# Transformer blocks with linear attention, mixture of experts and two streams

A Trainium2 kernel in Tile, and a series of changes to it. Each change is traced through the code, then its result is given.

The kernel runs transformer layers over 256 tokens; most weights stream in on the sync queue and are split into high and low float32r parts, and each product with them is three matmuls accumulated in PSUM. Activations live in 512-column units of one SBUF tag, `u`, with 53 slots, each given at a unit's first write. In `moe`, `experts(0, ...)` serves the first 128 tokens of each expert, and a second call with `base` = P runs inside `tc.If(n > P)` when an expert has more. That block is scheduled as one unit: nothing outside is interleaved with it, it starts only when enough slots are free for its body, and its body is planned around the tiles that the body names. The copies at its end name `cx` and `h`, which live across the block.

## The inputs

The reference program's inputs, by name, type and shape:

~~~text
x: float32 [1, 256, 1024]
attn_norm: float32 [2, 1024]
ffn_norm: float32 [2, 1024]
kv_norm: float32 [1024]
final_norm: float32 [1024]
gla_w_in: float32 [1, 1024, 3088]
gla_w_gate_up: float32 [1, 16, 512]
gla_b_gate: float32 [1, 512]
gla_head_norm: float32 [1, 256]
gla_w_out: float32 [1, 1024, 1024]
sb_w_kv: float32 [1024, 2048]
sb_w_q: float32 [1, 1024, 1024]
sb_w_out: float32 [1, 1024, 1024]
ffn_w_gate: float32 [1, 1024, 2816]
ffn_w_up: float32 [1, 1024, 2816]
ffn_w_down: float32 [1, 2816, 1024]
moe_w_router: float32 [1, 1024, 8]
moe_w_gate: float32 [1, 8, 1024, 3584]
moe_w_up: float32 [1, 8, 1024, 3584]
moe_w_down: float32 [1, 8, 3584, 1024]
c_2: float32 [1, 1024]
ctx_2: float32 [1, 256, 1024]
c_ctx_2: float32 [1024]
ada_w_2: float32 [2, 1024, 6144]
ada_b_2: float32 [2, 6144]
norm1_g_2: float32 [2, 1024]
norm2_g_2: float32 [2, 1024]
ab_w_in_2: float32 [1, 1024, 3088]
a_ln_g_2: float32 [1, 512]
a_ln_b_2: float32 [1, 512]
a_ws_2: float32 [1, 4, 128, 128]
a_bs_2: float32 [1, 4, 128]
b_conv_w_2: float32 [1, 3, 1536]
b_a_log_2: float32 [1, 2, 4]
b_dt_bias_2: float32 [1, 2, 4]
b_norm_g_2: float32 [1, 128]
ab_w_out_2: float32 [1, 1024, 1024]
mla_w_in_2: float32 [1, 1024, 704]
mla_q_norm_g_2: float32 [1, 384]
mla_kv_norm_g_2: float32 [1, 256]
mla_w_uq_2: float32 [1, 384, 1536]
mla_w_ukv_2: float32 [1, 256, 2048]
mla_w_out_2: float32 [1, 1024, 1024]
ffn_w_up_2: float32 [2, 1024, 5632]
ffn_conv_w_2: float32 [2, 3, 5632]
ffn_w_down_2: float32 [2, 2816, 1024]
final_g_2: float32 [1024]
~~~

## The kernel

This version passes the check below. Parts that the changes do not touch are left out, as marked.

~~~python
from contextlib import ExitStack
import numpy as np
import concourse.bass as bass
import concourse.tile as tile
from concourse import mybir
F32 = mybir.dt.float32
F32R = mybir.dt.float32r
BF16 = mybir.dt.bfloat16
I32 = mybir.dt.int32
U32 = mybir.dt.uint32
AF = mybir.ActivationFunctionType
ALU = mybir.AluOpType
AX = mybir.AxisListType
PSUM = bass.MemoryType.PSUM
DRAM = bass.MemoryType.DRAM
P = 128
D = 1024
KD = D // P
T = 256
EPS = 1e-6
FFN = 2816
FT = FFN // P
EDIM = 3584
NE = 8
CH = 2048
SUB = 1024
RAWB, HIB = 4, 4
# ... lines 28 to 47 left out
CONSTS, COFF = _consts()
def _late():
# ... lines 50 to 63 left out
    col = np.tile(np.arange(64, dtype=f), T // 64)
# ... lines 65 to 69 left out
LATE = _late()
COLS = [
# ... lines 72 to 77 left out
    def add(name, v):
        nonlocal o
        off[name] = (o, v.shape[1])
        o += v.shape[1]
        parts.append(v)
# ... lines 83 to 88 left out
def pack_wide(inp):
    ln_g = np.broadcast_to(inp["a_ln_g_2"].reshape(1, 512), (P, 512))
    ln_b = np.broadcast_to(inp["a_ln_b_2"].reshape(1, 512), (P, 512))
    bs = np.broadcast_to(inp["a_bs_2"].reshape(1, 512), (P, 512))
    ws = inp["a_ws_2"][0].transpose(2, 0, 1).reshape(P, 512)
    return np.ascontiguousarray(np.concatenate([ln_g, ln_b, bs, ws], axis=1))
def pack_gate(inp):
    return np.ascontiguousarray(np.concatenate([inp["gla_w_gate_up"][0], inp["gla_b_gate"]], axis=0))
def fm(x):
    return np.ascontiguousarray(x.reshape(x.shape[0], -1, P).transpose(2, 1, 0))
WEIGHT_NAMES = (
# ... lines 100 to 103 left out
PAR_COLS = sum(n for _, n in COLS) + KD * NE + 16
class Weights:
    def __init__(self):
        self.at, self.items, self.size = {}, [], 0
    def chunk(self, name, lead, k0, kc, cols):
        key = (name, lead, k0, kc, tuple(cols))
        if key not in self.at:
            n = kc * sum(b - a for a, b in cols)
            self.at[key] = (self.size, n)
            self.items.append(key)
            self.size += P * n
        return self.at[key]
# ... lines 116 to 129 left out
    def __init__(self, K, nk, w, dt=F32, name="f"):
        self.w, self.nk = w, nk
        self.u = [K.unit(dt, name) for _ in range((nk * w + 511) // 512)]
    def __call__(self, k, a=0, b=None):
        u, o = divmod(k * self.w, 512)
        return self.u[u][:, o + a:o + (self.w if b is None else b)]
class Kern:
    def __init__(self, ctx, tc, wts, a, units=53):
        self.ctx, self.tc, self.nc, self.a, self.wts = ctx, tc, tc.nc, a, wts
        nc = self.nc
        self.cp = ctx.enter_context(tc.tile_pool(name="cp", bufs=1))
        self.wp = ctx.enter_context(tc.tile_pool(name="wp", bufs=2))
        self.tp = ctx.enter_context(tc.tile_pool(name="tp", bufs=6))
        self.up = ctx.enter_context(tc.tile_pool(name="up", bufs=units))
        self.dp = ctx.enter_context(tc.tile_pool(name="dp", bufs=1, space=DRAM))
        self.pm = ctx.enter_context(tc.tile_pool(name="pm", bufs=4, space=PSUM))
        self.px = ctx.enter_context(tc.tile_pool(name="px", bufs=4, space=PSUM))
# ... lines 147 to 149 left out
        cst = self.cp.tile([P, CONSTS.shape[1]], F32, name="cst")
        par = self.cp.tile([P, PAR_COLS], F32, name="par")
# ... lines 152 to 158 left out
        self.ones = self.cp.tile([P, P], F32, name="ones")
        nc.vector.memset(self.ones, 1.0)
    def consts(self):
        nc, a = self.nc, self.a
        nc.scalar.dma_start(self.par, a["par"])
        nc.scalar.dma_start(self.cst, a["cst"])
        self.wr = self.pc["wr"]
        w = self.wr.rearrange("p (k e) -> p k e", k=KD)
        nc.vector.tensor_mul(w, w, self.pc["ffn_norm"][:, 8:16, None].to_broadcast([P, KD, NE]))
    def nm(self, s):
        self.n += 1
        return f"{s}_{self.n}"
    def unit(self, dt=F32, name="u"):
        return self.up.tile([P, 512], dt, name=self.nm(name), tag="u")
    def tmp(self, w=512, dt=F32, tag="t", bufs=None):
        return self.tp.tile([P, w], dt, name=self.nm(tag), tag=tag, bufs=bufs)
    def small(self, w):
        return self.tp.tile([P, 16], F32, name=self.nm("sm"), tag="sm", bufs=16)[:, :w]
    def psm(self):
        return self.pm.tile([P, 512], F32, name=self.nm("mm"), tag="mm")
    def psx(self):
        return self.px.tile([P, 512], F32, name=self.nm("ax"), tag="ax")
    def mm(self, out, lhsT, rhs, start=True, stop=True):
        self.nc.tensor.matmul(out, lhsT, rhs, start=start, stop=stop)
    def mm3(self, out, lh, ll, rh, rl, start, stop):
        self.mm(out, lh, rh, start=start, stop=False)
        self.mm(out, lh, rl, start=False, stop=False)
        self.mm(out, ll, rh, start=False, stop=stop)
    def raw(self, name, lead, k0, kc, cols):
        o, n = self.wts.chunk(name, lead, k0, kc, cols)
        src = self.a["wts"][o:o + P * n].rearrange("(p n) -> p n", p=P)
        raw = self.wp.tile([P, CH], F32, name=self.nm("raw"), tag="raw", bufs=RAWB)
        self.nc.sync.dma_start(raw[:, :n], src)
        step = n // kc * max(1, SUB * kc // n)
        return [raw[:, i:min(i + step, n)] for i in range(0, n, step)]
    def weights(self, name, lead, k0, kc, cols, background=True):
        c = sum(b - a for a, b in cols)
        wh, wl = [], []
        for raw in self.raw(name, lead, k0, kc, cols):
            w = raw.shape[1]
            hi = self.wp.tile([P, SUB], F32R, name=self.nm("whi"), tag="whi", bufs=HIB)[:, :w]
            lo = self.wp.tile([P, SUB], F32R, name=self.nm("wlo"), tag="wlo", bufs=HIB)[:, :w]
            self.split(hi, lo, raw)
            wh += [hi[:, i:i + c] for i in range(0, w, c)]
            wl += [lo[:, i:i + c] for i in range(0, w, c)]
        if background and self.bg is not None:
            self.bg_step()
        return wh, wl
    def bg_step(self):
        self.bg_credit += self.bg_rate
        while self.bg is not None and self.bg_credit >= 1.0:
            self.bg_credit -= 1.0
            if next(self.bg, None) is None:
                self.bg = None
    def bg_finish(self):
        if self.bg is not None:
            for _ in self.bg:
                pass
            self.bg = None
    def split(self, hi, lo, src):
        self.nc.scalar.activation(hi, src, AF.Copy)
        self.nc.vector.tensor_sub(lo, src, hi.bitcast(F32))
    def lin_w(self, w, K, c0, ncol, rhs, N, evict, cw=256, m0=0, k_off=0, parts=1):
        kc = max(1, min(K, CH // cw))
        for c in range(0, ncol, cw):
            cc = min(cw, ncol - c)
            ms = [(m, min(P, cc - m)) for m in range(0, cc, P)]
            pss = [self.psm() for _ in ms]
            for k0 in range(0, K, kc):
                kn = min(kc, K - k0)
                wh, wl = self.weights(*w, k_off + k0, kn, [(c0 + c, c0 + c + cc)])
                for q in range(parts):
                    ns = slice(q * N // parts, (q + 1) * N // parts)
                    for ps, (m, mw) in zip(pss, ms):
                        for k in range(kn):
                            rh, rl = rhs(k0 + k)
                            self.mm3(ps[:mw, ns], wh[k][:, m:m + mw], wl[k][:, m:m + mw], rh[:, ns], rl[:, ns],
                                     k0 + k == 0 and q == 0, k0 + k == K - 1 and q == parts - 1)
            for ps, (m, mw) in zip(pss, ms):
                evict(m0, ps[:mw, :N])
                m0 += 1
    def lin_x(self, w, K, c0, ncol, lhs, tiles, evict):
        for c in range(0, ncol, 512):
            pss = [self.psm() for _ in range(tiles)]
            for k0 in range(0, K, 4):
                kn = min(4, K - k0)
                wh, wl = self.weights(*w, k0, kn, [(c0 + c, c0 + c + 512)])
                for t in range(tiles):
                    for k in range(kn):
                        lh, ll = lhs(k0 + k, t)
                        self.mm(pss[t], lh, wh[k], start=k0 + k == 0, stop=False)
                        self.mm(pss[t], ll, wh[k], start=False, stop=False)
                        self.mm(pss[t], lh, wl[k], start=False, stop=k0 + k == K - 1)
            for t in range(tiles):
                evict(t, c, pss[t])
    def sums(self, groups, w):
        n = len(groups)
        ps = self.psx()
        for g, xs in enumerate(groups):
            for i, x in enumerate(xs):
                sq = self.tmp()[:, :w]
                self.nc.scalar.activation(sq, x, AF.Square)
                for t in range(w // P):
                    self.mm(ps[:, t * n + g:t * n + g + 1], sq[:, t * P:(t + 1) * P], self.ones[:, 0:1],
                            start=g == 0 and i == 0 and t == 0,
                            stop=g == n - 1 and i == len(xs) - 1 and t == w // P - 1)
        return ps[:, :n * (w // P)]
    def square(self, x, gain=None):
        nc = self.nc
        sq = [self.tmp() for _ in x.u]
        for i, (q, u) in enumerate(zip(sq, x.u)):
            if gain is None:
                nc.scalar.activation(q, u, AF.Square)
            else:
                for j in range(2):
                    cs = slice(j * T, j * T + T)
                    nc.scalar.activation(q[:, cs], u[:, cs], AF.Square, scale=gain[:, 2 * i + j:2 * i + j + 1])
            if i > 0:
                nc.vector.tensor_add(sq[0], sq[0], q)
        nc.vector.tensor_add(sq[0][:, :T], sq[0][:, :T], sq[0][:, T:])
        return sq[0][:, :T]
    def stream_sums(self, squares):
        n = len(squares)
        with self.tc.high_priority(offset=self.hp):
            ps = self.psx()
            for s, square in enumerate(squares):
                sq = square()
                for t in range(2):
                    c = 2 * s + t
                    self.mm(ps[:, c:c + 1], sq[:, t * P:(t + 1) * P], self.ones[:, 0:1],
                            start=c == 0, stop=c == 2 * n - 1)
        return ps[:, :2 * n]
    def stream_rstd(self, xs):
        with self.tc.high_priority(offset=self.hp):
            return self.rsqrt(self.stream_sums([lambda x=x: self.square(x) for x in xs]), D, EPS)
    def stream_rows(self, rs, s=0):
        with self.tc.high_priority(offset=self.hp):
            return self.rows(rs[:, 2 * s:2 * s + 2], 1, T, 0)
    def rsqrt(self, src, n, bias):
        nc = self.nc
        w = src.shape[1]
        v, y, t = self.small(w), self.small(w), self.small(w)
        if isinstance(bias, float):
            nc.vector.tensor_scalar(v, src, 1.0 / n, bias, op0=ALU.mult, op1=ALU.add)
        else:
            nc.vector.scalar_tensor_tensor(v, src, 1.0 / n, bias, op0=ALU.mult, op1=ALU.add)
        nc.vector.tensor_scalar(y.bitcast(I32), v.bitcast(I32), -0.5, float(0x5F3759DF), op0=ALU.mult, op1=ALU.add)
        nc.vector.tensor_scalar(v, v, -0.5, None, op0=ALU.mult)
        for _ in range(3):
            if w <= 2:
                for c in range(w):
                    nc.vector.scalar_tensor_tensor(t[:, c:c + 1], y[:, c:c + 1], v[:, c:c + 1], y[:, c:c + 1],
                                                   op0=ALU.mult, op1=ALU.mult)
            else:
                nc.vector.tensor_mul(t, y, y)
                nc.vector.tensor_mul(t, t, v)
            nc.vector.scalar_tensor_tensor(y, t, 1.5, y, op0=ALU.add, op1=ALU.mult)
        return y
    def row(self, out, col, mat):
        self.mm(out, col.to_broadcast([P, P]), mat)
    def rows(self, rs, n, w, g):
        ps = self.psx()
        for t in range(w // P):
            self.row(ps[:, t * P:(t + 1) * P], rs[:, t * n + g:t * n + g + 1], self.ident)
        return ps[:, :w]
    def norm(self, xs, n, w, outs, rs=None):
        if rs is None:
            rs = self.rows(self.rsqrt(self.sums([xs], w), n, EPS), 1, w, 0)
        for k, x in enumerate(xs):
            for out in outs:
                self.norm_block(k, x, rs, w, *out)
    def norm_block(self, k, x, rs, w, g, sh, hi, lo, full):
        nc = self.nc
        t = full(k) if full else self.tmp()[:, :w]
        nc.vector.scalar_tensor_tensor(t, x, g(k), rs, op0=ALU.mult, op1=ALU.mult)
        if hi is None:
            return
        if sh is None:
            self.split(hi(k), lo(k), t)
        else:
            nc.scalar.activation(hi(k), t, AF.Identity, bias=sh(k))
            nc.vector.scalar_tensor_tensor(lo(k), t, sh(k), hi(k).bitcast(F32), op0=ALU.add, op1=ALU.subtract)
    def stream_norm(self, x, outs):
        self.norm([x(k) for k in range(KD)], D, T,
                  [(lambda k, g=g: g[:, k:k + 1], None, h, l, f) for g, h, l, f in outs], rs=self.stream_rows(self.stream_rstd([x])))
    def norm1(self, x, gain):
        dst = (FMT(self, KD, T, F32R, "h"), FMT(self, KD, T, F32R, "l"))
        self.stream_norm(x, [(gain, *dst, None)])
        return dst
    def norm_mod(self, streams, l, i):
        N = T * len(streams)
        h = FMT(self, KD, N, F32R, "h"), FMT(self, KD, N, F32R, "l")
        rs = self.stream_rstd([x for x, _, _ in streams])
        rs = [self.stream_rows(rs, i) for i in range(len(streams))]
        for k in range(KD):
            for (x, s, o), r in zip(streams, rs):
                self.mod_block(h, k, x, s, o, l, i, r, self.gain[l][:, s, i, :])
        return h
    def mod_block(self, h, k, x, s, o, l, i, rows, gain):
        self.norm_block(k, x(k), rows, T, lambda k: gain[:, k:k + 1], lambda k: self.m(l, s, 3 * i)[:, k:k + 1],
                        lambda k: h[0](k, o, o + T), lambda k: h[1](k, o, o + T), None)
    def block2_context(self):
        cx = self.load("cx")
        h = FMT(self, KD, 2 * T, F32R, "h"), FMT(self, KD, 2 * T, F32R, "l")
        rows = self.stream_rows(self.stream_rstd([cx]))
        for k in range(KD):
            self.mod_block(h, k, cx, 1, 0, 0, 0, rows, self.gain[0][:, 1, 0, :])
        self.cx, self.h = cx, h
    def block2_latent(self, x):
        nc = self.nc
        g1, g12 = self.pc["final_norm"], self.small(8)
        nc.vector.tensor_mul(g12, g1, self.gain[0][:, 0, 0, :])
        sums = self.stream_sums([lambda: self.square(x), lambda: self.square(x, g1)])
        with self.tc.high_priority(offset=self.hp):
            r1 = self.rsqrt(sums[:, 0:2], D, EPS)
            v, r12 = self.small(2), self.small(2)
            nc.vector.tensor_mul(v, r1, r1)
            nc.vector.tensor_mul(v, v, sums[:, 2:4])
            nc.vector.tensor_mul(r12, r1, self.rsqrt(v, D, EPS))
            rows = self.stream_rows(r12)
        for k in range(KD):
            self.mod_block(self.h, k, x, 0, T, 0, 0, rows, g12)
        rows = self.stream_rows(r1)
        for k in range(KD):
            self.norm_block(k, x(k), rows, T, lambda k: g1[:, k:k + 1], None, None, None, x)
    def load(self, name):
        x = FMT(self, KD, T, F32, "x")
        for i, u in enumerate(x.u):
            self.nc.sync.dma_start(u.rearrange("p (k t) -> p k t", k=2), self.a[name][:, 2 * i:2 * i + 2, :])
        return x
    def resid(self, x):
        return lambda m, ps: self.nc.vector.tensor_add(x(m), ps, x(m))
    def gla(self, x):
        nc, pc = self.nc, self.pc
        W = ("gla_w_in", 0)
        glr, wgu = self.unit(name="glr")[:32, :T], self.unit(name="wgu")[:32]
        nc.gpsimd.dma_start(wgu[:17, :], self.a["gate"])
        tri = self.unit(name="tri")[:, :T]
        nc.gpsimd.dma_start(tri, self.a["late"][0, :, :T])
        nc.vector.memset(glr, 1.0)
        hh, hl = self.norm1(x, pc["attn_norm"][:, 0:8])
        rhs = lambda k: (hh(k), hl(k))
        lhs = lambda k, t: (hh(k, t * P, t * P + P), hl(k, t * P, t * P + P))
        self.lin_w(W, KD, 2048, 16, rhs, T, lambda m, ps: nc.vector.tensor_copy(glr[:16, :], ps))
        la = [self.unit(name="la") for _ in range(2)]
        for t in range(2):
            ps = self.psx()
            self.mm(ps, glr[:17, t * P:(t + 1) * P], wgu[:17, :])
            ab, e, l1 = self.tmp(), self.tmp(), self.tmp()
            nc.scalar.activation(ab, ps, AF.Abs)
            nc.scalar.activation(e, ab, AF.Exp, scale=-1.0)
            nc.scalar.activation(l1, e, AF.Ln, bias=1.0)
            nc.vector.scalar_tensor_tensor(la[t], ps, 0.0, l1, op0=ALU.min, op1=ALU.subtract)
        qT, kT = FMT(self, 4, T), FMT(self, 4, T)
        v = {(t, c): self.unit(name="v") for t in range(2) for c in range(2)}
        sr = FMT(self, KD, T)
        self.lin_w(W, KD, 0, 512, rhs, T,
                   lambda m, ps: nc.scalar.activation(qT(m), ps, AF.Copy, scale=float(P ** -0.5)))
        self.lin_w(W, KD, 512, 512, rhs, T, lambda m, ps: nc.vector.tensor_copy(kT(m), ps))
        self.lin_x(W, KD, 1024, 1024, lhs, 2, lambda t, c, ps: nc.vector.tensor_copy(v[t, c // 512], ps))
        qd, eb, kend, attn = FMT(self, 4, T), FMT(self, 4, T), FMT(self, 4, T), FMT(self, 4, T)
        for u in attn.u:
            nc.gpsimd.memset(u, 0.0)
        for h in range(4):
            for t in range(2):
# ... lines 424 to 442 left out
        for t in range(2):
            for h in range(4):
# ... lines 445 to 449 left out
                for c in range(2):
# ... lines 451 to 456 left out
                    if n < 3:
# ... lines 458 to 460 left out
                        s2 = self.tp.tile([P, T], F32, name=self.nm("S"), tag="S", bufs=6)
# ... lines 462 to 489 left out
        def ev_g(m, ps):
            sg[m] = self.tmp()[:, :T]
            nc.scalar.activation(sg[m], ps, AF.Silu)
        def ev_u(m, ps):
            t = self.tmp()[:, :T]
            nc.vector.tensor_mul(t, ps, sg[m])
            self.split(fh(m), fl(m), t)
# ... lines 497 to 500 left out
    def stick(self, x):
# ... lines 502 to 506 left out
        KV = ("sb_w_kv", ())
        self.lin_w(KV, KD, 0, D, lambda k: (kh(k), kl(k)), T, lambda m, ps: nc.vector.tensor_copy(kT(m), ps))
        self.lin_w(("sb_w_q", 0), KD, 0, D, lambda k: (qh(k), ql(k)), T,
                   lambda m, ps: nc.scalar.activation(qT(m), ps, AF.Copy, scale=float(P ** -0.5)))
        oh, ol = FMT(self, KD, T, F32R), FMT(self, KD, T, F32R)
        negl, msk = self.c["neg_lo"], self.c["strict_up"]
        ngo = self.cp.tile([P, P], F32, name="ngo")
        nc.vector.memset(ngo, -1.0)
        W = T + P
        ws = {}
        mb = msk[:, None, :].to_broadcast([P, 2, P])
        for h in range(8):
            z = self.psm()
            self.mm(z[:, :T], kT(h, 0, P), qT(h))
            self.mm(z[:, T:W], kT(h, P, T), qT(h, P, T))
            ab, e, l1 = self.tmp()[:, :W], self.tmp()[:, :W], self.tmp()[:, :W]
            nc.scalar.activation(ab, z[:, :W], AF.Abs)
            nc.scalar.activation(e, ab, AF.Exp, scale=-1.0)
            nc.scalar.activation(l1, e, AF.Ln, bias=1.0)
            s, lb = self.tmp()[:, :W], self.tmp()[:, :W]
            nc.vector.scalar_tensor_tensor(s, z[:, :W], 0.0, l1, op0=ALU.max, op1=ALU.add)
            nc.vector.tensor_sub(lb, z[:, :W], s)
            dg = s.rearrange("p (a b) -> p a b", b=P)[:, 0:3:2, :]
            nc.vector.tensor_mul(dg, dg, mb)
            ls = self.psx()
            self.mm(ls[:, :T], negl, s[:, :T], start=True, stop=False)
            self.mm(ls[:, P:T], ngo, s[:, T:W], start=False, stop=True)
            self.mm(ls[:, T:W], negl, s[:, T:W])
            nc.vector.tensor_add(lb, ls[:, :W], lb)
# ... lines 536 to 539 left out
            ws[h] = w
        self.lin_x(KV, KD, D, D, lambda k, t: (kh(k, t * P, t * P + P), kl(k, t * P, t * P + P)), 2,
                   lambda t, c, ps: nc.vector.tensor_copy(v[t, c // 512], ps))
        for h in range(8):
            o = self.psx()
            cs = slice((h % 4) * P, (h % 4) * P + P)
            w = ws[h]
            self.mm(o[:, :T], v[0, h // 4][:, cs], w[:, :T], start=True, stop=False)
            self.mm(o[:, P:T], v[1, h // 4][:, cs], w[:, T:W], start=False, stop=True)
            self.split(oh(h), ol(h), o[:, :T])
        self.lin_w(("sb_w_out", 0), KD, 0, D, lambda k: (oh(k), ol(k)), T, self.resid(x))
    def moe(self, x):
        nc, pc, tc = self.nc, self.pc, self.tc
        hth = {(t, c): self.unit(F32R, "hth") for t in range(2) for c in range(2)}
        htl = {(t, c): self.unit(F32R, "htl") for t in range(2) for c in range(2)}
        rt = self.cp.tile([P, 3, 2, NE], F32, name="route")
        M, G, pos = rt[:, 0], rt[:, 1], rt[:, 2]
        cnt = self.small(2)
        cnti = self.cp.tile([P, 1], I32, name="cnti")
        xg = FMT(self, KD, T)
        wr = self.wr.rearrange("p (k e) -> p k e", k=KD)
        gain = pc["ffn_norm"][:, 8:16]
        sums = self.stream_sums([lambda: self.square(x)])
        with tc.high_priority(offset=self.hp):
            lgT = self.psx()
            for k in range(KD):
                self.mm(lgT[:NE, :T], wr[:, k, :], x(k), start=k == 0, stop=k == KD - 1)
                nc.scalar.activation(xg(k), x(k), AF.Copy, scale=gain[:, k:k + 1])
            lg = self.tmp()[:NE, :T]
            nc.vector.tensor_copy(lg, lgT[:NE, :T])
            lt = self.psx()
            for t in range(2):
                nc.tensor.transpose(lt[:, t * NE:(t + 1) * NE], lg[:, t * P:(t + 1) * P], self.ident[:NE, :NE])
            rs = self.rsqrt(sums, D, EPS)
        two = lambda w: self.small(2 * w).rearrange("p (t c) -> p t c", t=2)
        lg, v8, fi, g, g0, g1 = (two(w) for w in (8, 8, 8, 4, 1, 1))
        i8 = self.tp.tile([P, 16], U32, name=self.nm("i8"), tag="i8", bufs=1).rearrange("p (t c) -> p t c", t=2)
        nc.vector.tensor_mul(lg, lt[:, :2 * NE].rearrange("p (t e) -> p t e", t=2),
                             rs[:, :, None].to_broadcast([P, 2, NE]))
        for t in range(2):
            nc.vector.max(v8[:, t], lg[:, t])
# ... lines 581 to 583 left out
        nc.scalar.activation(g[:, :, 1], g[:, :, 0], AF.Exp)
        io = self.c["iota"][:, None, :NE].to_broadcast([P, 2, NE])
        oh = [two(8), two(8)]
        for i in range(2):
            nc.vector.tensor_tensor(oh[i], io, fi[:, :, i:i + 1].to_broadcast([P, 2, NE]), op=ALU.is_equal)
        nc.vector.tensor_add(M, oh[0], oh[1])
        su = self.c["strict_up"]
        ps = self.psx()
        self.mm(ps[:, 0:16], su, M.rearrange("p t e -> p (t e)"), start=True, stop=False)
        self.mm(ps[:, 8:16], self.ones, M[:, 0, :], start=False, stop=True)
        nc.vector.tensor_copy(pos, ps[:, 0:16].rearrange("p (t e) -> p t e", t=2))
        nc.vector.tensor_scalar(g[:, :, 2], g[:, :, 1], 1.0, None, op0=ALU.add)
        nc.vector.reciprocal(g[:, :, 3], g[:, :, 2])
        nc.vector.tensor_mul(g[:, :, 1], g[:, :, 1], g[:, :, 3])
        nc.vector.tensor_mul(oh[0], oh[0], g[:, :, 3:4].to_broadcast([P, 2, NE]))
        nc.vector.tensor_mul(oh[1], oh[1], g[:, :, 1:2].to_broadcast([P, 2, NE]))
        nc.vector.tensor_add(G, oh[0], oh[1])
        for t in range(2):
            for c in range(2):
                ps = self.psm()
                for k in range(4):
                    nc.tensor.transpose(ps[:, k * P:(k + 1) * P], xg(4 * c + k, t * P, t * P + P), self.ident)
                nc.scalar.activation(hth[t, c], ps, AF.Copy, scale=rs[:, t:t + 1])
                nc.vector.scalar_tensor_tensor(htl[t, c], ps, rs[:, t:t + 1], hth[t, c].bitcast(F32),
                                               op0=ALU.mult, op1=ALU.subtract)
        ps = self.psx()
        for t in range(2):
            self.mm(ps[:, :NE], self.ones, M[:, t, :], start=t == 0, stop=t == 1)
        nc.vector.tensor_reduce(cnt[:, 0:1], ps[:, :NE], axis=AX.X, op=ALU.max)
        nc.vector.tensor_copy(cnti, cnt[:, 0:1])
        self.mark("experts")
        self.experts(0, x, hth, htl, M, G, pos)
        n = nc.values_load(cnti[0:1, 0:1], min_val=0, max_val=2 * P,
                           skip_runtime_bounds_check_because="a count of 256 tokens is at most 256")
        with tc.If(n > P):
            self.experts(P, x, hth, htl, M, G, pos)
            for u in self.cx.u + self.h[0].u + self.h[1].u:
                nc.vector.tensor_copy(u[:, :1], u[:, :1])
    def experts(self, base, x, hth, htl, M, G, pos):
        nc = self.nc
        io = self.c["iota"]
        if base:
            io = self.tmp()[:, :P]
            nc.vector.tensor_scalar(io, self.c["iota"], float(base), None, op0=ALU.add)
        nxt = self.gather(0, io, hth, htl, M, G, pos)
        for e in range(NE):
            j = e % 2
            if j == 0:
                xh, xl, pT, gs = nxt
            lhs = lambda k, t: (xh(k, j * P, j * P + P), xl(k, j * P, j * P + P))
            y, hs, chunks = [None, None], {}, EDIM // 512
            def down(c):
                if c == 0:
                    y[:] = self.psm(), self.psm()
                for k0 in (4 * c, 4 * c + 2):
                    wh, wl = self.weights("moe_w_down", (0, e), k0, 2, [(0, D)])
                    for kk in range(2):
                        k = k0 + kk
                        lh, ll = (h_[:, (k % 4) * P:(k % 4 + 1) * P] for h_ in hs[c])
                        st, sp = k == 0, k == EDIM // P - 1
                        for hf in range(2):
                            cs = slice(hf * 512, hf * 512 + 512)
                            self.mm(y[hf], lh, wh[kk][:, cs], start=st, stop=False)
                            self.mm(y[hf], ll, wh[kk][:, cs], start=False, stop=False)
                            self.mm(y[hf], lh, wl[kk][:, cs], start=False, stop=sp)
                hs.pop(c)
            for c in range(chunks):
                sg, ht = self.tmp(), self.tmp()
                self.lin_x(("moe_w_gate", (0, e)), KD, c * 512, 512, lhs, 1,
                           lambda t, cc, ps: nc.scalar.activation(sg, ps, AF.Silu))
                self.lin_x(("moe_w_up", (0, e)), KD, c * 512, 512, lhs, 1,
                           lambda t, cc, ps: nc.vector.tensor_mul(ht, ps, sg))
                ps = self.psx()
                for k in range(4):
                    nc.tensor.transpose(ps[:, k * P:(k + 1) * P], ht[:, k * P:(k + 1) * P], self.ident)
                hs[c] = self.unit(F32R, "eh"), self.unit(F32R, "el")
                self.split(*hs[c], ps)
                if c > 0:
                    down(c - 1)
                if base == 0 and e == NE - 1 and c == 2:
                    self.block2_context()
                if j == 1 and e + 1 < NE and c == (chunks - 1 if base else 4):
                    nxt = self.gather(e + 1, io, hth, htl, M, G, pos)
            down(chunks - 1)
            yh = [self.unit(F32R, "yh") for _ in range(2)]
            yl = [self.unit(F32R, "yl") for _ in range(2)]
            for hf in range(2):
                nc.scalar.activation(yh[hf], y[hf], AF.Copy, scale=gs[:, j:j + 1])
                nc.vector.scalar_tensor_tensor(yl[hf], y[hf], gs[:, j:j + 1], yh[hf].bitcast(F32),
                                               op0=ALU.mult, op1=ALU.subtract)
            for i, u in enumerate(x.u):
                ps = self.psx()
                for q in range(2):
                    m = 2 * i + q
                    ms = slice((m % 4) * P, (m % 4) * P + P)
                    o = ps[:, q * T:(q + 1) * T]
                    self.mm(o, yh[m // 4][:, ms], pT[:, j * T:(j + 1) * T], start=True, stop=False)
                    self.mm(o, yl[m // 4][:, ms], pT[:, j * T:(j + 1) * T], start=False, stop=True)
                nc.vector.tensor_add(u, ps, u)
    def gather(self, e, io, hth, htl, M, G, pos):
        nc = self.nc
        xh, xl = FMT(self, KD, T, F32R, "xh"), FMT(self, KD, T, F32R, "xl")
        pr = self.unit(F32R, "pr").rearrange("p (t s) -> p t s", t=2)
        for t in range(2):
            for q in range(2):
                nc.vector.tensor_scalar(pr[:, t, q * P:(q + 1) * P], io, pos[:, t, e + q:e + q + 1],
                                        M[:, t, e + q:e + q + 1], op0=ALU.is_equal, op1=ALU.mult)
        for k in range(KD):
            ps = self.psx()
            ks = slice((k % 4) * P, (k % 4) * P + P)
            for i, src in enumerate((hth, htl)):
                for t in range(2):
                    self.mm(ps[:, i * T:(i + 1) * T], src[t, k // 4][:, ks], pr[:, t, :], start=t == 0, stop=t == 1)
            nc.scalar.activation(xh(k), ps[:, :T], AF.Copy)
            nc.vector.tensor_copy(xl(k), ps[:, T:])
        pT = self.unit(F32R, "pT")
        gs = self.small(2)
        psg = self.psx()
        for q in range(2):
            for t in range(2):
                self.mm(psg[:, q:q + 1], pr[:, t, q * P:(q + 1) * P].bitcast(F32), G[:, t, e + q:e + q + 1],
                        start=t == 0, stop=t == 1)
        nc.vector.tensor_copy(gs, psg[:, 0:2])
        ps = self.psx()
        for q in range(2):
            for t in range(2):
                nc.tensor.transpose(ps[:, (2 * q + t) * P:(2 * q + t + 1) * P],
                                    pr[:, t, q * P:(q + 1) * P].bitcast(F32), self.ident)
        nc.scalar.activation(pT, ps, AF.Copy)
        return xh, xl, pT, gs
    def rms_out(self, x, gain):
        self.stream_norm(x, [(gain, None, None, x)])
    def ada(self):
        nc, pc = self.nc, self.pc
        cT = self.cp.tile([P, KD, 32], F32, name="cT")
# ... lines 719 to 721 left out
        self.mod = [self.cp.tile([P, 2, 48], F32, name=f"mod{l}") for l in range(2)]
        self.gain = [self.cp.tile([P, 2, 2, 8], F32, name=f"gain{l}") for l in range(2)]
# ... lines 724 to 747 left out
    def m(self, l, s, j):
        return self.mod[l][:, s, j * 8:(j + 1) * 8]
    def start_ada(self, rate):
        self.bg, self.bg_rate, self.bg_credit = self.ada(), rate, 0.0
    def conv3(self, out, ps, w, N):
        nc = self.nc
        nc.scalar.activation(out, ps, AF.Copy, scale=w(1))
        o3 = out.rearrange("p (s t) -> p s t", t=T)
        p3 = ps.rearrange("p (s t) -> p s t", t=T)
        nc.vector.scalar_tensor_tensor(o3[:, :, 1:], p3[:, :, :T - 1], w(0), o3[:, :, 1:], op0=ALU.mult, op1=ALU.add)
        nc.vector.scalar_tensor_tensor(o3[:, :, :T - 1], p3[:, :, 1:], w(2), o3[:, :, :T - 1],
                                       op0=ALU.mult, op1=ALU.add)
    def gate_resid(self, streams, l, j):
        def ev(m, ps):
            for x, s, o in streams:
                self.nc.vector.scalar_tensor_tensor(x(m), ps[:, o:o + T], self.m(l, s, j)[:, m:m + 1], x(m),
                                                    op0=ALU.mult, op1=ALU.add)
        return ev
    def conv_ffn(self, l, streams):
        nc = self.nc
        N = T * len(streams)
# ... lines 769 to 777 left out
            def ev_g(m, ps):
                y = self.tmp()[:, :N]
                self.conv3(y, ps, col(m), N)
                sg[m] = self.tmp()[:, :N]
                nc.scalar.activation(sg[m], y, AF.Silu)
            def ev_u(m, ps):
                y = self.tmp()[:, :N]
                self.conv3(y, ps, col(m), N)
                nc.vector.tensor_mul(y, y, sg[m - FT])
                i = m - FT - hf * per
                self.split(fh(i), fl(i), y)
# ... lines 789 to 795 left out
    def spill(self, streams):
        out = []
        for x in streams:
            m = self.dp.tile([P, KD, T], F32, name=self.nm("spill"))
            for i, u in enumerate(x.u):
                self.nc.gpsimd.dma_start(m[:, 2 * i:2 * i + 2, :], u.rearrange("p (k t) -> p k t", k=2))
            out.append((x, m))
        return out
    def unspill(self, spilled):
        for x, m in spilled:
            x.u = [self.unit(name="x") for _ in x.u]
            for i, u in enumerate(x.u):
                self.nc.gpsimd.dma_start(u.rearrange("p (k t) -> p k t", k=2), m[:, 2 * i:2 * i + 2, :])
    def ab_mixer(self, cx, lat):
# ... lines 810 to 814 left out
        W, WO = ("ab_w_in_2", 0), ("ab_w_out_2", 0)
        ab = self.unit(name="ab")[:16]
        self.lin_w(W, KD, 3072, 16, rhs, N, lambda m, ps: nc.vector.tensor_copy(ab, ps), parts=2)
        G = self.gdn_gates(ab)
        qkv = {}
        def ev_qkv(m, ps):
            y = self.tmp()
            self.conv3(y, ps, lambda tap: pc["b_conv_w_2"][:, tap * 12 + m:tap * 12 + m + 1], N)
            qkv[m] = self.unit(name="qkv")
            nc.scalar.activation(qkv[m], y, AF.Silu)
# ... lines 825 to 843 left out
        hold = [self.wp.tile([P, CH], F32R, name=self.nm("ya"), tag="raw", bufs=RAWB) for _ in range(2)]
# ... lines 845 to 857 left out
    def a_mixer(self, h):
        nc = self.nc
        W, N = ("ab_w_in_2", 0), 2 * T
        wide = self.wp.tile([P, CH], F32, name=self.nm("wide"), tag="raw", bufs=RAWB)
# ... lines 862 to 864 left out
        def ev_v(t, c, ps):
            y = vn[t] = self.unit(name="vn")
            nc.scalar.activation(y, ps, AF.Gelu)
            st, mv = self.small(6), self.small(2)
            nc.vector.bn_stats(st, y)
            nc.vector.bn_aggr(mv, st)
            rs = self.rsqrt(mv[:, 1:2], 1.0, EPS)
            nc.vector.tensor_scalar(y, y, mv[:, 0:1], rs, op0=ALU.subtract, op1=ALU.mult)
            nc.vector.tensor_mul(y, y, ln_g)
            nc.vector.tensor_add(y, y, ln_b)
        self.lin_x(W, KD, 512, 512, lambda k, t: (h[0](k, t * P, t * P + P), h[1](k, t * P, t * P + P)), 4, ev_v)
        def ev_u(g, ps):
            u = self.tmp()
            nc.scalar.activation(u, ps, AF.Gelu)
            ps = self.psx()
            for t in range(4):
                self.mm(ps[:, t * P:(t + 1) * P], vn[t][:, g * P:(g + 1) * P], ws[:, g * P:(g + 1) * P])
            y = out[g] = self.unit(name="ya")
            nc.vector.tensor_add(y.rearrange("p (t i) -> p t i", t=4), ps.rearrange("p (t i) -> p t i", t=4),
                                 bs[:, None, g * P:(g + 1) * P].to_broadcast([P, 4, P]))
            nc.vector.tensor_mul(y, y, u)
        self.lin_w(W, KD, 0, 512, lambda k: (h[0](k), h[1](k)), N, ev_u)
        return out
    def gdn_gates(self, ab):
# ... lines 889 to 894 left out
        g = cp.tile([P, 9, 32], F32, name="gdng")
# ... lines 896 to 918 left out
        gc = cp.tile([P, 2, 4, 4], F32, name="gc")
        flat = lambda x: x.rearrange("p d t h -> p (d t h)")
        nc.vector.tensor_scalar(flat(gc), ps[:, :32], -1.0, None, op0=ALU.mult)
        er = cp.tile([P, 2, 4, 4], F32, name="er")
        nc.scalar.activation(flat(er), ps[:, 32:64], AF.Exp)
        bg = cp.tile([P, 2, 4, 4], F32, name="bg")
        nc.scalar.activation(flat(bg), ps[:, :32], AF.Exp)
        bq = cp.tile([P, 2, 32], F32, name="bq")
# ... lines 927 to 934 left out
        bP = cp.tile([P, 32], F32, name="bP")
# ... lines 936 to 938 left out
    def gdn_start(self, G):
        cut = lambda u: u.rearrange("p (q c) -> p q c", q=16)
        hold = self.wp.tile([P, CH], F32, name=self.nm("solve"), tag="raw", bufs=RAWB)
        out = {"solve": hold, "Dg": [cut(self.unit(name="Dg")), cut(hold[:, 512:1024])],
               "Of": [cut(self.unit(name="Of")) for _ in range(2)]}
        out["ge"] = self.cp.tile([P, 8, 8], F32, name="ge")
        out["nq"] = self.cp.tile([P, 4, 4], F32, name="nq")
# ... lines 946 to 973 left out
    def gdn_a(self, h, qkv, G, out):
# ... lines 975 to 981 left out
        for d in range(2):
# ... lines 983 to 993 left out
            E = self.tmp()
# ... lines 995 to 1026 left out
    def gdn_solve(self, G, out):
# ... lines 1028 to 1030 left out
        D, A, V = hold[:, :1024], hold[:, 1024:], hold[:, :1024]
# ... lines 1032 to 1037 left out
        A = n(A)
# ... lines 1039 to 1041 left out
        V = n(V)
# ... lines 1043 to 1051 left out
    def gdn_wys(self, hp, G, pre):
        nc = self.nc
        if hp == 0:
            pre["spread"] = [[self.unit(name="spread") for _ in range(2)] for _ in range(2)]
            for u in pre["spread"][0] + pre["spread"][1]:
                nc.gpsimd.memset(u, 0.0)
            pre["zz"] = self.cp.tile([1, 512], BF16, name="zz")
            nc.gpsimd.memset(pre["zz"], 0.0)
        return [c for h in (2 * hp, 2 * hp + 1) for c in self.gdn_wy(h, G, pre)]
    def gdn_b(self, hp, ch, pre, sg):
# ... lines 1062 to 1067 left out
        S = {}
        for i in range(8):
# ... lines 1070 to 1083 left out
            for c, (h, d, op, u, wT, kd) in enumerate(ch):
                n, rr, cs, ns = at_i[c]
                if i < 7:
                    ps = self.psx()
                    self.mm(ps[:, :P], kd[rr, cs], u[rr, cs])
                    s2 = self.tp.tile([P, P], F32, name=self.nm("GS"), tag="GS", bufs=8)
# ... lines 1090 to 1165 left out
    def rope(self, dst, x, n):
        nc = self.nc
        ps = self.psx()
        self.mm(ps[:n, :T], self.rot[:n, :n], x)
        t = self.tmp()[:n, :T]
        nc.vector.tensor_mul(t, ps[:n, :T], self.cs[:n, T:])
        nc.vector.tensor_mul(dst, x, self.cs[:n, :T])
        nc.vector.tensor_add(dst, dst, t)
    def mla(self, cx, lat):
        nc, pc = self.nc, self.pc
        N = 2 * T
# ... lines 1177 to 1179 left out
        W = ("mla_w_in_2", 0)
# ... lines 1181 to 1271 left out
    def mark(self, name):
        pass
# ... lines 1274 to 1301 left out
def kernel(**inputs):
# ... lines 1303 to 1310 left out
    a = {n: nc.dram_tensor(f"in_{n}", v.shape, F32, kind="ExternalInput").ap() for n, v in arrays.items()}
    total = sum(int(np.prod(inp[n].shape)) for n in WEIGHT_NAMES) + P * KD * 64
    a["wts"] = nc.dram_tensor("in_wts", (total,), F32, kind="ExternalInput").ap()
    a["out"] = nc.dram_tensor("out_x", (P, KD, T), F32, kind="ExternalOutput").ap()
# ... lines 1315 to 1324 left out
~~~

## The check

Each version is built for the chip and then run in the instruction-level simulator with its race detector on. The run must end, and the outputs must be finite and agree with the reference within bounds. A version can fail by a data race (a PSUM bank conflict among them), a semaphore race, a deadlock, NaN or inf, wrong values, a read of memory that it has not written, or a refusal by the build. The simulator fills memory that was never written with NaN and refuses most reads of bytes that still belong to an earlier tile. Tile gives a tile its slot at its first write; tiles of one tag take their slots in the order in which the code first writes them, while other ready work may be reordered; a deadlock over slots is found when the kernel is built.

## Change 1, to the kernel above

~~~diff
--- before.py
+++ after.py
@@ -327,10 +327,14 @@
         for k, x in enumerate(xs):
             for out in outs:
                 self.norm_block(k, x, rs, w, *out)
-    def norm_block(self, k, x, rs, w, g, sh, hi, lo, full):
+    def norm_block(self, k, x, rs, w, g, sh, hi, lo, full, eng=None):
         nc = self.nc
         t = full(k) if full else self.tmp()[:, :w]
-        nc.vector.scalar_tensor_tensor(t, x, g(k), rs, op0=ALU.mult, op1=ALU.mult)
+        if eng is None:
+            nc.vector.scalar_tensor_tensor(t, x, g(k), rs, op0=ALU.mult, op1=ALU.mult)
+        else:
+            eng.tensor_scalar(t, x, g(k), None, op0=ALU.mult)
+            eng.tensor_mul(t, t, rs)
         if hi is None:
             return
         if sh is None:
@@ -660,11 +664,11 @@
                 self.split(*hs[c], ps)
                 if c > 0:
                     down(c - 1)
-                if base == 0 and e == NE - 1 and c == 2:
-                    self.block2_context()
                 if j == 1 and e + 1 < NE and c == (chunks - 1 if base else 4):
                     nxt = self.gather(e + 1, io, hth, htl, M, G, pos)
             down(chunks - 1)
+            if base == 0 and e == NE - 1:
+                self.block2_context()
             yh = [self.unit(F32R, "yh") for _ in range(2)]
             yl = [self.unit(F32R, "yl") for _ in range(2)]
             for hf in range(2):
~~~

The change gives `norm_block` an optional `eng` argument that no caller passes, and moves the `block2_context()` call from the last expert's chunk 2 to just after its `down(chunks - 1)`. Two things are to be checked: whether `norm_block` with `eng=None` computes the same values as before, and whether the `cx` and `h` units find slots of tag `u` ahead of `yh` and `yl`.

`norm` passes `*out`, five values that end in `full`; `mod_block` ends its argument list with `None` for `full`, and `block2_latent` ends its own with `x`. All of these leave `eng` at `None`, so `t` still comes from `nc.vector.scalar_tensor_tensor(t, x, g(k), rs, op0=ALU.mult, op1=ALU.mult)`, and the lines that form `hi` and `lo` are untouched. The values are the same.

At the new call the units are at most `x` 4, `hth` and `htl` 8, `xh` and `xl` 8, `pr` and `pT` 2, and two `eh`/`el` pairs 4. `cx` adds 4, `h` with its low half 16, and `yh`/`yl` 4. The sum is 50 of 53, so `cx` and `h` find slots ahead of `yh`.

At `tc.If` the body names `x`, `hth`, `htl`, `cx` and `h`, which are 32 units, and is planned in the other 21. Its fullest point is the next gather: `xh`/`xl` 8, `pT` 1, the last pair 2 and 10 new units make at most 21. The copies read column 0, inside the context half already written. The block can start.

Verdict: it passes the check.

Result: the version passed the check.

## Change 2, to the kernel above

~~~diff
--- before.py
+++ after.py
@@ -263,8 +263,9 @@
                             start=g == 0 and i == 0 and t == 0,
                             stop=g == n - 1 and i == len(xs) - 1 and t == w // P - 1)
         return ps[:, :n * (w // P)]
-    def square(self, x, gain=None):
-        nc = self.nc
+    def square(self, x, gain=None, eng=None):
+        nc = self.nc
+        eng = eng or nc.vector
         sq = [self.tmp() for _ in x.u]
         for i, (q, u) in enumerate(zip(sq, x.u)):
             if gain is None:
@@ -660,11 +661,11 @@
                 self.split(*hs[c], ps)
                 if c > 0:
                     down(c - 1)
-                if base == 0 and e == NE - 1 and c == 2:
-                    self.block2_context()
                 if j == 1 and e + 1 < NE and c == (chunks - 1 if base else 4):
                     nxt = self.gather(e + 1, io, hth, htl, M, G, pos)
             down(chunks - 1)
+            if base == 0 and e == NE - 1:
+                self.block2_context()
             yh = [self.unit(F32R, "yh") for _ in range(2)]
             yl = [self.unit(F32R, "yl") for _ in range(2)]
             for hf in range(2):
~~~

The change gives `square` an `eng` argument that its body does not use, and moves `block2_context()` from the last expert's chunk 2 to after its `down(chunks - 1)`. Two things are to be checked: whether the `cx` and `h` units get slots of tag `u` before `yh` and `yl` are written, and whether the accumulators `y` keep their PSUM banks until they are evicted.

`square` binds `eng`, but its sums still call `nc.vector.tensor_add`, so it computes what it did. After `down(chunks - 1)` of the last expert, tag `u` carries at most `x` 4, `hth`/`htl` 8, `xh`/`xl` 8, `pr` and `pT` 2 and two pairs 4. `cx` brings 4 and `h` with its low half 16, then `yh`/`yl` 4: 50 of 53. The context units are written first without needing a slot from `yh`.

`y[:] = self.psm(), self.psm()` takes two of the four `mm` banks, and their last readers are the lines that fill `yh[hf]` and `yl[hf]`. Between these, `block2_context` takes only `psx` tiles, one in `stream_sums` and one in `rows`, from the separate four banks of `ax`. The Trainium skill's PSUM page limits what a first matmul clears to its own bank, so `y` survives, and `h` never waits for an `mm` bank.

Inside `tc.If` the copies remain, so 12 + 20 = 32 units are planned around. The body's peak, at most 8 + 1 + 2 + 10 = 21 at its gather, fits the rest.

Verdict: it passes the check.

Result: the version passed the check.

## Change 3, on top of change 1

~~~diff
--- before.py
+++ after.py
@@ -263,8 +263,9 @@
                             start=g == 0 and i == 0 and t == 0,
                             stop=g == n - 1 and i == len(xs) - 1 and t == w // P - 1)
         return ps[:, :n * (w // P)]
-    def square(self, x, gain=None):
-        nc = self.nc
+    def square(self, x, gain=None, eng=None):
+        nc = self.nc
+        eng = eng or nc.vector
         sq = [self.tmp() for _ in x.u]
         for i, (q, u) in enumerate(zip(sq, x.u)):
             if gain is None:
@@ -274,8 +275,8 @@
                     cs = slice(j * T, j * T + T)
                     nc.scalar.activation(q[:, cs], u[:, cs], AF.Square, scale=gain[:, 2 * i + j:2 * i + j + 1])
             if i > 0:
-                nc.vector.tensor_add(sq[0], sq[0], q)
-        nc.vector.tensor_add(sq[0][:, :T], sq[0][:, :T], sq[0][:, T:])
+                eng.tensor_add(sq[0], sq[0], q)
+        eng.tensor_add(sq[0][:, :T], sq[0][:, :T], sq[0][:, T:])
         return sq[0][:, :T]
     def stream_sums(self, squares):
         n = len(squares)
@@ -358,16 +359,21 @@
             for (x, s, o), r in zip(streams, rs):
                 self.mod_block(h, k, x, s, o, l, i, r, self.gain[l][:, s, i, :])
         return h
-    def mod_block(self, h, k, x, s, o, l, i, rows, gain):
+    def mod_block(self, h, k, x, s, o, l, i, rows, gain, eng=None):
         self.norm_block(k, x(k), rows, T, lambda k: gain[:, k:k + 1], lambda k: self.m(l, s, 3 * i)[:, k:k + 1],
-                        lambda k: h[0](k, o, o + T), lambda k: h[1](k, o, o + T), None)
-    def block2_context(self):
-        cx = self.load("cx")
-        h = FMT(self, KD, 2 * T, F32R, "h"), FMT(self, KD, 2 * T, F32R, "l")
-        rows = self.stream_rows(self.stream_rstd([cx]))
+                        lambda k: h[0](k, o, o + T), lambda k: h[1](k, o, o + T), None, eng)
+    def block2_context(self, stage):
+        nc = self.nc
+        if stage == 0:
+            self.cx = self.load("cx")
+            return
+        cx = self.cx
+        h = self.h = FMT(self, KD, 2 * T, F32R, "h"), FMT(self, KD, 2 * T, F32R, "l")
+        rows = self.tmp()[:, :T]
+        nc.scalar.activation(rows, self.stream_rows(self.rsqrt(self.stream_sums([lambda: self.square(cx, eng=nc.gpsimd)]),
+                                                               D, EPS)), AF.Copy)
         for k in range(KD):
-            self.mod_block(h, k, cx, 1, 0, 0, 0, rows, self.gain[0][:, 1, 0, :])
-        self.cx, self.h = cx, h
+            self.mod_block(h, k, cx, 1, 0, 0, 0, rows, self.gain[0][:, 1, 0, :], nc.gpsimd)
     def block2_latent(self, x):
         nc = self.nc
         g1, g12 = self.pc["final_norm"], self.small(8)
@@ -564,6 +570,7 @@
         wr = self.wr.rearrange("p (k e) -> p k e", k=KD)
         gain = pc["ffn_norm"][:, 8:16]
         sums = self.stream_sums([lambda: self.square(x)])
+        self.block2_context(0)
         with tc.high_priority(offset=self.hp):
             lgT = self.psx()
             for k in range(KD):
@@ -662,13 +669,14 @@
                     nc.tensor.transpose(ps[:, k * P:(k + 1) * P], ht[:, k * P:(k + 1) * P], self.ident)
                 hs[c] = self.unit(F32R, "eh"), self.unit(F32R, "el")
                 self.split(*hs[c], ps)
-                if c > 0:
+                if base and c > 0:
                     down(c - 1)
-                if j == 1 and e + 1 < NE and c == (chunks - 1 if base else 4):
-                    nxt = self.gather(e + 1, io, hth, htl, M, G, pos)
-            down(chunks - 1)
+            if j == 1 and e + 1 < NE:
+                nxt = self.gather(e + 1, io, hth, htl, M, G, pos)
             if base == 0 and e == NE - 1:
-                self.block2_context()
+                self.block2_context(1)
+            for c in range(chunks - 1 if base else 0, chunks):
+                down(c)
             yh = [self.unit(F32R, "yh") for _ in range(2)]
             yl = [self.unit(F32R, "yl") for _ in range(2)]
             for hf in range(2):
~~~

The change loads `cx` early in `moe`, moves part of the context block's arithmetic to GpSimd, and for `base == 0` runs all `down` calls after the gather and `block2_context(1)`. Two things are to be checked: whether every operand handed to `nc.gpsimd` lies in SBUF, and whether tag `u` has slots for seven `eh`/`el` pairs beside the other live units.

`square(cx, eng=nc.gpsimd)` adds `tmp` tiles of pool `tp`. In `norm_block` the engine gets `t`, a `tmp`; `x`, a unit of `cx`; and a column of `self.gain[0]`, from pool `cp`. The remaining operand, `rs`, would be a `psx` tile, but `nc.scalar.activation(rows, ..., AF.Copy)` first moves it to a `tmp`. The Trainium skill's PSUM page bars GpSimd from PSUM; every operand here is in SBUF. The product is still `x` times gain times `rs`.

With `x` 4, `hth`/`htl` 8 and the early `cx` 4 held, 37 slots remain for `base == 0`. An odd expert with a gather needs `xh`/`xl` 8, `pT` 1, seven pairs 14, ten new units and `yh`/`yl` 4: at most 37. The last expert has no gather. Its `xh`/`xl` end with chunk 6, whose matmuls need nothing from `h`, so `pT` 1, pairs 14, `h` 16 and `yh`/`yl` 4 make 35.

In `tc.If` the copies still name `cx` and `h`: 32 occupied, 21 left. With `base` set, `down(c - 1)` stays in the loop, so the gather peaks at no more than 8 + 1 + 2 + 10 = 21.

Verdict: it passes the check.

Result: the version passed the check.

## Change 4, on top of change 2

~~~diff
--- before.py
+++ after.py
@@ -263,9 +263,8 @@
                             start=g == 0 and i == 0 and t == 0,
                             stop=g == n - 1 and i == len(xs) - 1 and t == w // P - 1)
         return ps[:, :n * (w // P)]
-    def square(self, x, gain=None, eng=None):
-        nc = self.nc
-        eng = eng or nc.vector
+    def square(self, x, gain=None):
+        nc = self.nc
         sq = [self.tmp() for _ in x.u]
         for i, (q, u) in enumerate(zip(sq, x.u)):
             if gain is None:
@@ -618,8 +617,6 @@
                            skip_runtime_bounds_check_because="a count of 256 tokens is at most 256")
         with tc.If(n > P):
             self.experts(P, x, hth, htl, M, G, pos)
-            for u in self.cx.u + self.h[0].u + self.h[1].u:
-                nc.vector.tensor_copy(u[:, :1], u[:, :1])
     def experts(self, base, x, hth, htl, M, G, pos):
         nc = self.nc
         io = self.c["iota"]
@@ -632,38 +629,33 @@
             if j == 0:
                 xh, xl, pT, gs = nxt
             lhs = lambda k, t: (xh(k, j * P, j * P + P), xl(k, j * P, j * P + P))
-            y, hs, chunks = [None, None], {}, EDIM // 512
-            def down(c):
-                if c == 0:
-                    y[:] = self.psm(), self.psm()
-                for k0 in (4 * c, 4 * c + 2):
-                    wh, wl = self.weights("moe_w_down", (0, e), k0, 2, [(0, D)])
-                    for kk in range(2):
-                        k = k0 + kk
-                        lh, ll = (h_[:, (k % 4) * P:(k % 4 + 1) * P] for h_ in hs[c])
-                        st, sp = k == 0, k == EDIM // P - 1
-                        for hf in range(2):
-                            cs = slice(hf * 512, hf * 512 + 512)
-                            self.mm(y[hf], lh, wh[kk][:, cs], start=st, stop=False)
-                            self.mm(y[hf], ll, wh[kk][:, cs], start=False, stop=False)
-                            self.mm(y[hf], lh, wl[kk][:, cs], start=False, stop=sp)
-                hs.pop(c)
-            for c in range(chunks):
+            hs = []
+            for c in range(0, EDIM, 512):
                 sg, ht = self.tmp(), self.tmp()
-                self.lin_x(("moe_w_gate", (0, e)), KD, c * 512, 512, lhs, 1,
+                self.lin_x(("moe_w_gate", (0, e)), KD, c, 512, lhs, 1,
                            lambda t, cc, ps: nc.scalar.activation(sg, ps, AF.Silu))
-                self.lin_x(("moe_w_up", (0, e)), KD, c * 512, 512, lhs, 1,
+                self.lin_x(("moe_w_up", (0, e)), KD, c, 512, lhs, 1,
                            lambda t, cc, ps: nc.vector.tensor_mul(ht, ps, sg))
                 ps = self.psx()
                 for k in range(4):
                     nc.tensor.transpose(ps[:, k * P:(k + 1) * P], ht[:, k * P:(k + 1) * P], self.ident)
-                hs[c] = self.unit(F32R, "eh"), self.unit(F32R, "el")
-                self.split(*hs[c], ps)
-                if c > 0:
-                    down(c - 1)
-                if j == 1 and e + 1 < NE and c == (chunks - 1 if base else 4):
-                    nxt = self.gather(e + 1, io, hth, htl, M, G, pos)
-            down(chunks - 1)
+                hh, hl = self.unit(F32R, "eh"), self.unit(F32R, "el")
+                self.split(hh, hl, ps)
+                hs.append((hh, hl))
+            if j == 1 and e + 1 < NE:
+                nxt = self.gather(e + 1, io, hth, htl, M, G, pos)
+            y = [self.psm(), self.psm()]
+            for k0 in range(0, EDIM // P, 2):
+                wh, wl = self.weights("moe_w_down", (0, e), k0, 2, [(0, D)])
+                for kk in range(2):
+                    k = k0 + kk
+                    lh, ll = (h_[:, (k % 4) * P:(k % 4 + 1) * P] for h_ in hs[k // 4])
+                    st, sp = k == 0, k == EDIM // P - 1
+                    for hf in range(2):
+                        cs = slice(hf * 512, hf * 512 + 512)
+                        self.mm(y[hf], lh, wh[kk][:, cs], start=st, stop=False)
+                        self.mm(y[hf], ll, wh[kk][:, cs], start=False, stop=False)
+                        self.mm(y[hf], lh, wl[kk][:, cs], start=False, stop=sp)
             if base == 0 and e == NE - 1:
                 self.block2_context()
             yh = [self.unit(F32R, "yh") for _ in range(2)]
~~~

The change computes all seven `hh`/`hl` pairs of an expert before its down projection, in both `experts` calls, and drops the copies on `cx` and `h` inside `tc.If`. Two things are to be checked: whether `cx` and `h` stay intact across `tc.If` without those copies, and whether the units live at once in each `experts` call fit the slots of tag `u`.

The removed lines copied column 0 of each unit onto itself, so they changed no value. `experts(P, ...)` writes `x` and tiles of its own, and `h` keeps its slots because its latent half is filled after the block. The data would stay intact, but those copies were the only lines of the body that named `cx` and `h`.

The body now names only `hth`, `htl` and `x`, 12 units, so it is planned over 53 − 12 = 41 slots. An odd expert alone has 33 units: `xh`/`xl` 8, `pT` 1, seven pairs 14 and ten for the next gather, and the whole body uses more units than those 41 slots. Outside, `h` with its low half holds 16 more. Even without `cx`, 28 slots are held and 25 are free.

The body's first unit is `pr` of `gather(0, ...)`, and the block cannot start until slots of `h` come free. `h` is released after `block2_latent` fills its latent half from `x`. That `x` is updated inside the block by `nc.vector.tensor_add(u, ps, u)`. The circle is closed, and the build finds a deadlock.

Verdict: it deadlocks.

Result: the version deadlocked.

~~~text
DeadlockException: Deadlock detected!
Tile pr_3248_14394 (needed by I-14383, BassTileConditionalBlock from kernel.py::618) is waiting for a slot of tag 'u' of pool 'up' (bufs=53); only 28 of that tag's slots are held (by h_3198_14263, h_3199_14264, h_3200_14265, h_3201_14266, h_3202_14267, h_3203_14268, h_3204_14269, h_3205_14270, hth_927_5321, hth_928_5322, hth_929_5323, hth_930_5324, htl_931_5325, htl_932_5326, htl_933_5327, htl_934_5328, l_3206_14271, l_3207_14272, l_3208_14273, l_3209_14274, l_3210_14275, l_3211_14276, l_3212_14277, l_3213_14278, x_1_82, x_2_83, x_3_84, x_4_85), but this control-flow block can't start until as [cut]
If the tiles on a line above must be live at the same time, raise bufs= for their tag or give some of them another tag.
  line 1309, in kernel: with tile.TileContext(nc) as tc:
~~~

## Change 5, on top of change 2

~~~diff
--- before.py
+++ after.py
@@ -263,9 +263,8 @@
                             start=g == 0 and i == 0 and t == 0,
                             stop=g == n - 1 and i == len(xs) - 1 and t == w // P - 1)
         return ps[:, :n * (w // P)]
-    def square(self, x, gain=None, eng=None):
-        nc = self.nc
-        eng = eng or nc.vector
+    def square(self, x, gain=None):
+        nc = self.nc
         sq = [self.tmp() for _ in x.u]
         for i, (q, u) in enumerate(zip(sq, x.u)):
             if gain is None:
@@ -632,38 +631,33 @@
             if j == 0:
                 xh, xl, pT, gs = nxt
             lhs = lambda k, t: (xh(k, j * P, j * P + P), xl(k, j * P, j * P + P))
-            y, hs, chunks = [None, None], {}, EDIM // 512
-            def down(c):
-                if c == 0:
-                    y[:] = self.psm(), self.psm()
-                for k0 in (4 * c, 4 * c + 2):
-                    wh, wl = self.weights("moe_w_down", (0, e), k0, 2, [(0, D)])
-                    for kk in range(2):
-                        k = k0 + kk
-                        lh, ll = (h_[:, (k % 4) * P:(k % 4 + 1) * P] for h_ in hs[c])
-                        st, sp = k == 0, k == EDIM // P - 1
-                        for hf in range(2):
-                            cs = slice(hf * 512, hf * 512 + 512)
-                            self.mm(y[hf], lh, wh[kk][:, cs], start=st, stop=False)
-                            self.mm(y[hf], ll, wh[kk][:, cs], start=False, stop=False)
-                            self.mm(y[hf], lh, wl[kk][:, cs], start=False, stop=sp)
-                hs.pop(c)
-            for c in range(chunks):
+            hs = []
+            for c in range(0, EDIM, 512):
                 sg, ht = self.tmp(), self.tmp()
-                self.lin_x(("moe_w_gate", (0, e)), KD, c * 512, 512, lhs, 1,
+                self.lin_x(("moe_w_gate", (0, e)), KD, c, 512, lhs, 1,
                            lambda t, cc, ps: nc.scalar.activation(sg, ps, AF.Silu))
-                self.lin_x(("moe_w_up", (0, e)), KD, c * 512, 512, lhs, 1,
+                self.lin_x(("moe_w_up", (0, e)), KD, c, 512, lhs, 1,
                            lambda t, cc, ps: nc.vector.tensor_mul(ht, ps, sg))
                 ps = self.psx()
                 for k in range(4):
                     nc.tensor.transpose(ps[:, k * P:(k + 1) * P], ht[:, k * P:(k + 1) * P], self.ident)
-                hs[c] = self.unit(F32R, "eh"), self.unit(F32R, "el")
-                self.split(*hs[c], ps)
-                if c > 0:
-                    down(c - 1)
-                if j == 1 and e + 1 < NE and c == (chunks - 1 if base else 4):
-                    nxt = self.gather(e + 1, io, hth, htl, M, G, pos)
-            down(chunks - 1)
+                hh, hl = self.unit(F32R, "eh"), self.unit(F32R, "el")
+                self.split(hh, hl, ps)
+                hs.append((hh, hl))
+            if j == 1 and e + 1 < NE:
+                nxt = self.gather(e + 1, io, hth, htl, M, G, pos)
+            y = [self.psm(), self.psm()]
+            for k0 in range(0, EDIM // P, 2):
+                wh, wl = self.weights("moe_w_down", (0, e), k0, 2, [(0, D)])
+                for kk in range(2):
+                    k = k0 + kk
+                    lh, ll = (h_[:, (k % 4) * P:(k % 4 + 1) * P] for h_ in hs[k // 4])
+                    st, sp = k == 0, k == EDIM // P - 1
+                    for hf in range(2):
+                        cs = slice(hf * 512, hf * 512 + 512)
+                        self.mm(y[hf], lh, wh[kk][:, cs], start=st, stop=False)
+                        self.mm(y[hf], ll, wh[kk][:, cs], start=False, stop=False)
+                        self.mm(y[hf], lh, wl[kk][:, cs], start=False, stop=sp)
             if base == 0 and e == NE - 1:
                 self.block2_context()
             yh = [self.unit(F32R, "yh") for _ in range(2)]
~~~

The change makes `experts` compute all seven `hh`/`hl` pairs before a single down-projection loop, for both values of `base`, and keeps the copies on `cx` and `h` inside `tc.If`. Two things are to be checked: whether the units live at once in each `experts` call fit the slots of tag `u`, and whether `hs[k // 4]` supplies the right block for every `k`.

For `base == 0`, `x`, `hth` and `htl` hold 12, leaving 41. An odd expert with a gather needs `xh`/`xl` 8, `pT` 1, pairs 14, the gather 10 and `yh`/`yl` 4: at most 37. At the last expert `xh`/`xl` are finished, so 1 + 14 + 20 + 4 = 39.

In `tc.If` the copies name `cx` and `h`, so 32 are occupied and the body is planned in 21. At an even expert `xh`/`xl` and `pT` take 9 and six pairs take 12. The seventh pair waits for `hs[0]`. The two `y` tiles follow chunk 6's tiles in tag `mm`, which need no unit to be evicted, so the matmuls for `k` 0 to 3 run and release `hs[0]`. At an odd expert `xh`/`xl` end with chunk 6; 1 + 14 + 10 = 25 exceeds 21 by four, and the down loop, which writes no unit, frees those for the gather.

`range(0, EDIM, 512)` has seven steps, and `k` runs from 0 to 27. `hs[k // 4]` is therefore the block at columns 512 · (k // 4), and `(k % 4) * P` selects its slice. Each `k` meets its own rows of the weight.

Verdict: it passes the check.

Result: the version passed the check.
